# A change to a kernel

A Trainium2 kernel in Tile. Each change is traced through the code before it is run; then its result is given, and at the end why.

## The inputs

From the reference program:

~~~python
D_MODEL = 2048
BATCH = 1
SEQ = 256
DEPTH = 2
CHUNK = 64
Q_BLOCK = 128
N_MIXERS = 2
N_A = (DEPTH + 1) // 2
N_B = DEPTH // 2
SB_HEADS = 16
SB_HEAD_DIM = D_MODEL // SB_HEADS
SB_IN = 3 * SB_HEADS * SB_HEAD_DIM
DSA_HEADS = 16
DSA_KV_HEADS = 4
DSA_GROUP = DSA_HEADS // DSA_KV_HEADS
DSA_HEAD_DIM = D_MODEL // DSA_HEADS
IDX_HEADS = 16
IDX_HEAD_DIM = 64
IDX_TOPK_MAX = 256
DSA_SIZES = (DSA_HEADS * DSA_HEAD_DIM,
             DSA_KV_HEADS * DSA_HEAD_DIM,
             DSA_KV_HEADS * DSA_HEAD_DIM,
             IDX_HEADS * IDX_HEAD_DIM,
             IDX_HEAD_DIM,
             IDX_HEADS)
DSA_IN = sum(DSA_SIZES)
REL_BUCKETS = 32
REL_MAX_DIST = 128
D_FF = 4 * D_MODEL
RMS_EPS = 1e-6
kernel_name = "hybrid_stickbreak_dsa_streaming_trunk"
_drawn_inputs = setup_inputs
def setup_inputs(seed: int = 0) -> dict:
    key = jax.random.key(seed)
    ks = jax.random.split(key, 13)
    f32 = jnp.float32
    d_in = D_MODEL ** -0.5
    return {
        "x": jax.random.normal(ks[0], (BATCH, SEQ, D_MODEL), f32),
        "norm_mix": 1.0 + 0.02 * jax.random.normal(ks[1], (DEPTH, D_MODEL), f32),
        "w_in_a": jax.random.normal(ks[2], (N_A, D_MODEL, SB_IN), f32) * d_in,
        "w_out_a": jax.random.normal(ks[3], (N_A, SB_HEADS * SB_HEAD_DIM, D_MODEL), f32) * (SB_HEADS * SB_HEAD_DIM) ** -0.5,
        "w_in_b": jax.random.normal(ks[4], (N_B, D_MODEL, DSA_IN), f32) * d_in,
        "w_out_b": jax.random.normal(ks[5], (N_B, DSA_HEADS * DSA_HEAD_DIM, D_MODEL), f32) * (DSA_HEADS * DSA_HEAD_DIM) ** -0.5,
        "q_norm_b": 1.0 + 0.02 * jax.random.normal(ks[6], (N_B, DSA_HEAD_DIM), f32),
        "k_norm_b": 1.0 + 0.02 * jax.random.normal(ks[7], (N_B, DSA_HEAD_DIM), f32),
        "rel_bias": 0.5 * jax.random.normal(ks[8], (DSA_HEADS, REL_BUCKETS), f32),
        "norm_mlp": 1.0 + 0.02 * jax.random.normal(ks[9], (DEPTH, D_MODEL), f32),
        "w_up": jax.random.normal(ks[10], (DEPTH, D_MODEL, D_FF), f32) * d_in,
        "w_down": jax.random.normal(ks[11], (DEPTH, D_FF, D_MODEL), f32) * D_FF ** -0.5,
    }
def setup_inputs(seed=0):
    import zlib
    import numpy as np
    out = dict(_drawn_inputs(seed))
    spreads = {}
    factors = {'q_norm_b': 8.0, 'k_norm_b': 8.0}
    for name, (base, spread) in spreads.items():
        noise = np.random.default_rng([zlib.crc32(name.encode()), seed]).standard_normal(out[name].shape)
        drawn = base * np.exp(spread * noise) if base else spread * noise
        out[name] = __import__('jax').numpy.asarray(drawn.astype(out[name].dtype))
    for name, factor in factors.items():
        out[name] = (out[name] * factor).astype(out[name].dtype)
    return out
~~~

## The kernel

This version passes the check below. Parts that the changes do not touch are left out, as marked.

~~~python
import collections
from contextlib import ExitStack
import concourse.bass as bass
import concourse.tile as tile
from concourse import mybir
from concourse.masks import make_identity
from concourse._compat import with_exitstack
F32 = mybir.dt.float32
F32R = mybir.dt.float32r
BF16 = mybir.dt.bfloat16
AF = mybir.ActivationFunctionType
OP = mybir.AluOpType
AX = mybir.AxisListType
PSUM = bass.MemoryType.PSUM
P = 128
D = 2048
S = 256
KT = D // P
HEADS = 16
KV = 4
GRP = HEADS // KV
IDX_D = 64
FF = 4 * D
CHUNK = 64
TOPK = 64
EPS = 1e-6
SCALE = P ** -0.5
NEG = -1e38
TAKEN = -3e38
OFF = -1e30
BUCKET_FROM = list(range(8)) + [8, 12, 16, 23, 32, 46, 64, 91]
REL = 383
WT = 1024
KB = WT // 512
QB = KT // KB
RAW = 6
NEAR = 5
ORDER = "s1a . s1b s5a . s5b s6a s6b . s7a s7b s3a s3b . s2a s4a s2b s4b G0 G1 G2 G3"
DEEP = 3
ADD = lambda p, s: True
LEAD = 2
FRONT = 3
PINNED = 24
WARM = 8
SEVEN = {"a": (0, 2), "b": (1, 3)}
INNER = {"a": (0, 1), "b": (2, 3)}
STEPS = ((37, 42, 42, 44, 45, 48, 50, 59, 59),
         (45, 46, 50, 52, 52, 57, 57, 68, 68),
         (59, 61, 61, 65, 66, 79, 85, 97, 105),
         (67, 73, 75, 79, 86, 89, 90, 107, 113),
         (87, 88, 88, 90, 91, 104, 105, 117, 117),
         (92, 95, 97, 103, 106, 109, 110, 121, 121),
         (107, 112, 114, 115, 116, 118, 118, 124, 124),
# ... lines 54 to 59 stand in the diff
    "mixer": ("G0 H0 s1 G1 s3 H1 G2 s6 H2 s5 G3 s7 H3 s2 G4 H4 s4 G5 H5", dict(
        T1a=1, T2a=3, T3a=5, T4a=11, P1=5, P6=7, P5=10, P7=11)),
    "mixer2": ("G0 H0 s1a s1b s3a s5a G1 H1 s6a s3b s5b G2 s6b s2b s2a H2 s4a s4b s7a s7b G3 H3", dict(
        T1a=1, T2a=4, T3a=5, T4a=13, T1b=3, T2b=8, T3b=11, T4b=13, P1=3, P6=12, P5=17, P7=19)),
}
class Item:
    def __init__(self, src, a, b, mm):
        self.src, self.a, self.b, self.mm, self.post = src, a, b, mm, []
        self.form, self.early, self.alone, self.raw = None, [], False, None
        self.name, self.mms = "", 6 * KB
class Step:
    def __init__(self, eng, cost, f, after, before, takes, uses):
        self.eng, self.cost, self.f, self.after = eng, cost, f, list(after)
        self.before, self.takes, self.uses = list(before), takes, list(uses)
        self.next, self.end, self.slot, self.soon = [], None, None, False
        for kind, other in self.after:
            if kind == "step":
                other.next.append(self)
class Room:
    def __init__(self, ring):
        self.ring, self.users = ring, []
class Plan:
    A, V, MM = 0.965, 1.135, 0.2267
    LAT = {"A": 1.5, "V": 2.0, "S": 2.0, "P": 3.0, "PE": 0.5}
    SURE = 3.0
    CALM = 3.0
    ISSUE = {"S": 0.33, "P": 1.2}
    AHEAD = {"A": 1.2, "V": 2.0}
    def __init__(self, items, lead, bufs, raw):
        self.items, self.lead, self.bufs, self.raw = items, lead, bufs, raw
        self.steps, self.hold, self.busy = [], [], collections.defaultdict(list)
        self.start = self.deep = 0
    def step(self, eng, cost, f, after=(), before=(), takes=None, uses=()):
        s = Step(eng, cost, f, after, before, takes, uses)
        for room in s.uses:
            room.users.append(s)
        if takes is not None:
            takes.users.append(s)
        self.steps.append(s)
        return s
    def run(self, start, rings, extra=16):
        items, lead = self.items, self.lead
        n = len(items)
        at = {id(it): i for i, it in enumerate(items)}
        cost = [it.mms * self.MM + sum(c for e, c in self.busy[i] if e == "PE")
                for i, it in enumerate(items)] + [12 * self.MM] * extra
        ideal = [0.0]
        for c in cost:
            ideal.append(ideal[-1] + c)
# ... lines 109 to 128 left out
        free = {"A": ideal[start], "V": ideal[start], "S": ideal[start], "P": ideal[start], "D": ideal[start]}
        slots = {ring: [(-1.0, None)] * k for ring, k in rings.items()}
# ... lines 131 to 136 left out
        self.held = {index(a): index(b) for a, b in self.hold}
# ... lines 138 to 156 left out
        def room_free(room):
            k = min(range(len(slots[room.ring])), key=lambda k: slot_time(room.ring, k))
            t = slot_time(room.ring, k)
            return k, t
        def slot_time(ring, k):
            t, room = slots[ring][k]
            if room is None:
                return t
            if any(u.end is None for u in room.users):
                return 1e9
            return max(u.end for u in room.users)
# ... lines 168 to 195 left out
        def place(s, i, t):
# ... lines 197 to 207 left out
            out[i].append(s)
            todo.remove(s)
        for i in range(start, n + extra):
            target = min(n, i + lead + 1)
            while split_to < target:
# ... lines 213 to 230 left out
                free["A"] = hi[j] = max(free["A"], r, f) + self.A
                free["V"] = lo[j] = max(free["V"], hi[j]) + self.V
                split_to += 1
            if i + 2 >= n:
                free["A"] = max(free["A"], pe) + self.A
                free["V"] = max(free["V"], free["A"]) + self.V
# ... lines 237 to 266 left out
            for eng, c in self.busy[i]:
                if eng != "PE":
                    free[eng] = max(free[eng], pe) + c
            more = True
            while more:
                more = False
                for s in todo[:60]:
# ... lines 274 to 279 left out
                    else:
                        b = max(free[s.eng], t)
                        nxt = pe + sum(cost[i + 1:i + 1 + lead])
                        room = nxt - (self.V + (self.A if s.eng == "A" else 0)) - b - s.cost
                        soon = [c for k in range(i + 1, i + lead + 1) for e, c in self.busy[k]
                                if e == s.eng]
                        room -= sum(soon) + (self.CALM if soon else 0.0)
# ... lines 287 to 290 left out
                        if not must and (room < self.AHEAD[s.eng] or idle > 0.4
                                         and b > pe or b < landed_at + self.SURE):
                            continue
                        if must and room < -6.0:
# ... lines 295 to 310 left out
def trunk(ctx, tc, x, x_t, gains_t, w_in_a, w_out_a, w_in_b, w_in_b_end, w_out_b, rel_bias, w_up, w_down, out):
# ... lines 312 to 314 left out
    wpool = ctx.enter_context(tc.tile_pool(name="wpool", bufs=3))
    tmp = ctx.enter_context(tc.tile_pool(name="tmp", bufs=2))
# ... lines 317 to 325 left out
    def copy(o, i, scale=1.0):
        pin(act.activation(o, i, AF.Copy, scale=scale))
# ... lines 328 to 336 left out
    def load_xT(n, js=(0, 1)):
        if n % 2 == 0 and 0 in js:
            staged[n // 2] = tmp.tile([P, 4, S], F32, name="jx", bufs=3)
# ... lines 340 to 345 left out
    room = tmp.tile([P, 2 * P], F32, name="junk", bufs=1)
    onesf, trif = room[:, :P], room[:, P:]
# ... lines 348 to 361 left out
    def prep_first(n, after=None):
        r = staged[n // 2][:, 2 * (n % 2):2 * (n % 2) + 2]
        for j in range(2):
            kt = 2 * n + j
            g = gains[:, kt:kt + 1]
            copy(xT[:, kt, 0, :], r[:, j, :], scale=g)
# ... lines 368 to 374 left out
    def later(n, f, *a):
        due[clock[0] + n].append(lambda: f(*a))
    def turned(parts, whole=False):
        n = sum(part.shape[1] // P for part in parts)
        y = tmp.tile([P, 8, P], F32, name="jx", bufs=3)[:, :n, :]
        m = 0
        for part in parts:
# ... lines 382 to 395 left out
    def to_features(parts, place, then, wait=0):
        y = turned(parts)
# ... lines 398 to 405 left out
    def any_tile():
        return tmp.tile([P, 8, P], F32, name="jx", bufs=3)
# ... lines 408 to 422 left out
    def block_room(z):
        return z.rearrange("p (j h) e -> p j (h e)", j=KB)
# ... lines 425 to 442 left out
    def turn(c, col, wait, squares=0):
        parts, high, low = turn_steps(c, col)
        y = y_view(any_tile())
        for t in range(2):
            turn_in(y, 4 * t, parts[t], lambda ins: None)
# ... lines 448 to 479 left out
    def row_scale():
        m = tmp.tile([P, 2], F32, name="rs_m", bufs=1)
        dve.tensor_reduce(m, ss, axis=AX.X, op=OP.add)
# ... lines 483 to 492 left out
    def high_first(wh, wl, tokens=2):
        for parts in (((0, wh), (1, wh)), ((0, wl),)):
            for t in range(tokens):
                for j in range(KB):
                    for part, wx in parts:
                        yield (t, j, part, wx, wx is wh and (j, part) == (0, 0),
                               wx is wl and j == KB - 1)
    def tokens_out(items, key, w, r0, c0, lhs, q, done, alone=False):
        def first(wh, wl):
            acc = accp.tile([P, 2, 512], F32, name="acc")
            accs[key] = [acc[:, t, :] for t in range(2)]
            L = lhs()
# ... lines 505 to 521 left out
        if q == QB - 1 and done is not None:
            it.post.append(lambda: done(accs.pop(key)))
        items.append(it)
# ... lines 525 to 534 left out
    def side_by_side(n, parts, m=2, late=0, turns=False):
        rest = [(g, q) for g in range(m) for q in range(parts - late, parts)]
        return ([(g, q) for q in range(parts - late) for g in range(m)]
                + (sorted(rest, key=lambda gq: gq[::-1]) if turns else rest)
                + [(g, q) for g in range(m, n) for q in range(parts)])
    def out_proj(items, w, L, next_col, m, alone=False):
        for g, q in side_by_side(4, QB, m, 2, alone):
            tokens_out(items, ("wo", g), w, 0, 512 * g, L, q,
                       lambda acc, g=g: add_residual(g, next_col, acc, wait=2 * g if g < m else 0),
                       alone=alone)
    def places():
        hooks = collections.defaultdict(list)
        def at(i, f, *a):
            hooks[i].append(lambda: f(*a))
        return hooks, at
    def sums(at, where, src, s, a, b, n=0):
        st = {}
# ... lines 552 to 570 left out
        for i, step in zip(where, (whole, four, high, low)):
            at(i, step)
    def seven_products(items, at, sec, w, r0, cols, left, role, S, last=False):
# ... lines 574 to 641 left out
        def one_set(n):
            qa, qb = SEVEN[n]
            room = sec[n]
# ... lines 645 to 648 left out
            def load_y():
                keep(nc.sync.dma_start(room["Y"], block(1, qa)))
            def t1():
                room["X"] = room["new X"]()
                keep(dve.tensor_sub(room["X"], room["Y"], raw("s1")))
            def t2():
                keep(dve.tensor_sub(room["Z"], raw("s3"), room["X"]))
            def t3():
                keep(dve.tensor_sub(room["Y"], raw("s3"), room["Y"]))
            def t4():
                keep(dve.tensor_sub(room["Z"], raw("s2"), room["Z"]))
            for name, lhs, src, *to in (
                    ("s1", own(qa, 0), block(0, qa)), ("s2", own(qb, 0), block(0, qb), (0, 0)),
                    ("s3", summed(3), block(1, qb), (1, 0)), ("s4", own(qb, 1), "Z", (0, 1)),
                    ("s5", summed(0), "X"), ("s6", summed(1), "Z"), ("s7", summed(2), "Y")):
                seven[name + n] = seventh(name + n, lhs, src, *to)
            items[max(base - 8, room.get("read", 0) + 1)].early.append(load_y)
            room["read"] = base + order.index("s7" + n) - LEAD
# ... lines 667 to 670 left out
        for name in order:
            it = seven[name] if name in seven else plain("GH".index(name[0]), int(name[1]))
            it.alone = True
            items.append(it)
# ... lines 675 to 678 left out
    class Weave:
        def __init__(self, items, deep=DEEP):
            self.items = items
            self.plan = Plan(items, deep, DEEP + 1, RAW)
            self.room = {n: {} for n in "ab"}
            self.make = {n: {} for n in "ab"}
# ... lines 685 to 688 left out
        def new(self, s, name):
            if name in self.make[s]:
                self.room[s][name] = self.make[s][name]()
            return self.room[s][name]
        def order(self, pairs, tail, names=ORDER):
            for p in pairs:
                for name in names.split():
                    if name != ".":
                        self.add(p, name)
                    elif tail:
                        self.items.append(tail.pop(0))
                tail += [p.by[f"H{i}"] for i in range(4)]
            self.items.extend(tail)
        def spread(self, steps):
            for i, more in steps.items():
                self.fixed[i] += [s.f for s in more]
            for i in sorted(self.fixed):
                past = i - len(self.items) + 1
                if past <= 0:
                    self.items[i].post += self.fixed[i]
                    continue
                for f in self.fixed[i]:
                    self.items[-1].post.append(lambda past=past, f=f: later(past, f))
        def go_around(self, part, cost, last, read_after, before_next, ring="y"):
            y, z = Room(ring), Room("jx")
# ... lines 714 to 722 left out
            a = self.plan.step("V", cost, turn, last, before_next, takes=y)
# ... lines 724 to 726 left out
        def border(self, c, next_col, a, by=99):
            n = len(self.items)
            parts, high, low = turn_steps(c, next_col)
            def squares():
                for t in range(2):
                    junk = tmp.tile([P, 512], BF16, name="junk", bufs=1)
                    keep(act.activation(junk, parts[t], AF.Square, accum_out=ss[:, t, c:c + 1]))
            b, z_in, z = self.go_around(lambda: [(4 * t, parts[t]) for t in range(2)], 1.2,
                                        after(a), [], [], "jx")
            self.plan.step("A", 1.5, squares, after(a), [("mm", n + 5)])
            h = self.plan.step("A", 1.6, lambda: high(by_token(z.tile)), after(z_in), uses=[z])
            self.plan.step("V", 2.0, lambda: low(by_token(z.tile)), after(h), [("mm", n + min(4 * c, by))],
                           uses=[z])
        def out_columns(self, w, left, S, src, ready, free, rooms, order, next_col):
            items, plan = self.items, self.plan
            plan.start, plan.deep = len(items) - 1, len(items) + 9
            for g, q in side_by_side(2, QB, 2, 2):
                tokens_out(items, ("wo", g), w, 0, 512 * g, left, q, None, alone=True)
            rest = items[-4:]
            del items[-4:]
            p = Pair(self, w, 0, [1024, 1536], left, S)
            self.order([p], rest[:], order)
            def since(i):
                return [("done", items[i])] if i is not None and i > plan.start else []
            names = {"s5": "X", "s7": "Y", "s4": "Z"}
            p.rooms_free = lambda s, name: since(rooms.get(s + names[name]))
            def into(c, acc):
                for t in range(2):
                    xc = xs[:, t, c * 512:(c + 1) * 512]
                    keep(dve.tensor_add(xc, acc[t], xc))
            def of_pair(c):
                o = getattr(p, "GH"[c])
                into(2 + c, [o[:, t, :] for t in range(2)])
            outs = [plan.step("V", 1.4, lambda g=g: into(g, accs.pop(("wo", g))),
                              [("done", rest[2 * g + 1])]) for g in range(2)]
            for g in range(2):
                self.border(g, next_col, outs[g], 1)
            p.bank_free = lambda: after(outs[0])
            for i, s in enumerate("ab"):
                self.sums_from(lambda i=i: src(i), since(ready[s]), since(free.get(s)),
                               [("mm", p.by["s5" + s])], lambda part, s=s: S(s, part))
            self.sets_of(p, None)
            self.seeds(p, None)
            self.border(2, next_col, plan.step("V", 1.4, lambda: of_pair(0), ends(p, "G")), 3)
            def last():
                of_pair(1)
                turn(3, next_col, 0, 4)
            self.fixed[len(items) - 1].append(last)
        def sets_of(self, p, prior):
            plan = self.plan
            for s in p.sets:
                R, (qa, qb) = self.room[s], INNER[s]
                by_dma = self.by_dma(p, s)
                by = {k[:2]: v for k, v in p.by.items() if k[0] == "s" and k[2] == s}
                def load_y(s=s, qa=qa):
                    keep(nc.sync.dma_start(self.new(s, "Y"), p.block(1, qa)))
                def t1(s=s, R=R, by=by):
                    keep(dve.tensor_add(self.new(s, "X"), R["Y"], raws_at[id(by["s1"])]))
                def t2(s=s, R=R, by=by):
                    keep(dve.tensor_add(self.new(s, "Z"), R["X"], raws_at[id(by["s3"])]))
                def t3(R=R, qb=qb, by=by, by_dma=by_dma):
                    if by_dma:
                        keep(pool.dma_start(R["Y"], p.block(1, qb), accum_op=OP.add))
                    else:
                        keep(dve.tensor_add(R["Y"], R["Y"], raws_at[id(by["s3"])]))
                def t4(R=R, by=by):
                    keep(dve.tensor_add(R["Z"], R["Z"], raws_at[id(by["s2"])]))
# ... lines 794 to 798 left out
                one = plan.step("V", Plan.V, t1, after(y) + [("raw", by["s1"])] + free("s5"),
                                [("split", by["s5"])])
                two = plan.step("V", Plan.V, t2, after(one) + [("raw", by["s3"])] + free("s4"),
# ... lines 802 to 804 left out
                else:
                    plan.step("V", Plan.V, t3, after(one) + [("raw", by["s3"])],
                              [("split", by["s7"])])
                plan.step("V", Plan.V, t4, after(two) + [("split", by["s6"]), ("raw", by["s2"])],
                          [("split", by["s4"])])
        def seeds(self, p, prior):
# ... lines 811 to 813 left out
            def second():
                p.two = self.copy()
                keep(act.activation(p.two, p.G[:, 1, :], AF.Copy))
            def third():
                p.three = self.copy()
# ... lines 819 to 827 left out
            plan.step("A", 0.5, first, done(p, "s1" + last), needs("s6a", "s2a"))
            a = plan.step("A", 0.5, second, done(p, "s6" + last) + before, needs("s7a"))
            b = plan.step("A", 0.5, third, done(p, "s7" + last) + before, needs("s2a"))
            a = plan.step("V", 0.6, fourth, done(p, "s5" + last) + after(a) + p.bank_free(),
                          needs("s3a"))
            b = plan.step("V", 0.6, fifth, after(a, b) + done(p, "s3" + last), needs("H0"))
            p.seed = [a, b]
        def sums_of(self, a, last, first, z, place):
# ... lines 836 to 842 left out
            def parts():
                return a(), *(place(part).rearrange("p (t k) (a i) -> p t k a i", t=2, a=4)
                              for part in range(2))
            def high():
                r, h, l = parts()
                keep(act.activation(h, r, AF.Copy))
            def low():
                r, h, l = parts()
                keep(dve.tensor_sub(l, r, h.bitcast(F32)))
            b = plan.step("V", 1.36, four, last, uses=[z])
            b = plan.step("A", 0.96, high, after(b), uses=[z])
            plan.step("V", Plan.V, low, after(b), first, uses=[z])
        def sums_from(self, src, ready, free, first, place):
            t, plan = {}, self.plan
            z = Room("jx")
# ... lines 858 to 863 left out
            b = plan.step("V", Plan.V, whole, ready, takes=z)
# ... lines 865 to 876 left out
    class Pair:
        def __init__(self, weave, w, r0, cols, left, S, sets="ab", last=False):
            self.weave, self.w, self.r0, self.cols, self.left = weave, w, r0, cols, left
# ... lines 880 to 884 left out
            for s in sets:
                for name, lhs, src, to in (
                        ("s1", self.own(INNER[s][0], 0), self.block(0, INNER[s][0]), ("G", 1)),
                        ("s5", self.sum(s, 3), "X", None), ("s6", self.sum(s, 0), "Z", ("G", 1)),
                        ("s3", self.sum(s, 1), self.block(1, INNER[s][1]), ("H", 0)),
                        ("s7", self.sum(s, 2), "Y", ("G", 1)),
                        ("s2", self.own(INNER[s][1], 0), self.block(0, INNER[s][1]), ("G", 0)),
                        ("s4", self.own(INNER[s][1], 1), "Z", ("G", 1))):
# ... lines 893 to 902 left out
        def product(self, name, s, lhs, src, to):
# ... lines 904 to 915 left out
            if isinstance(src, str):
                it.form = lambda: self.weave.room[s][src]
# ... lines 918 to 943 left out
    def mlp(l, next_col):
        items = []
        weave = Weave(items)
        plan, room, fixed = weave.plan, weave.room, weave.fixed
        weave.by_dma = ADD
        weave.copy = lambda: sec["pool"].tile([P, 512], F32, name="U", bufs=2)
        weave.y_tile = lambda: sec["pool"].tile([P, 8, P], F32, name="y", bufs=1)
        sec = {}
        def begin(pl):
            sec["pool"] = pl
            sec["Sx"] = pl.tile([P, 2, 2, 4 * KB, P], F32R, name="half", bufs=3)
            for n in "ab":
                sec["Sh", n] = pl.tile([P, 2, 4 * KB, P], F32R, name="S" + n, bufs=1)
                for name in "XYZ":
                    room[n][name] = pl.tile([P, KB, 512], F32, name=name + n, bufs=1)
# ... lines 959 to 964 left out
        def pair(up, f, n, last=False):
            first = 2048 * f if up else 0
            p = Pair(weave, w_up[l] if up else w_down[l], 0 if up else 2048 * f,
# ... lines 968 to 976 left out
        for f in range(3):
            pairs.append(pair(True, f + 1, 0))
# ... lines 979 to 984 left out
        for i in range(5):
            weave.add(up0, f"G{i}", f"H{i}")
        weave.add(up0, "G5", "G6", "G7")
        weave.order(pairs, [up0.by[f"H{i}"] for i in range(5, QB)])
        def must_free(p, c):
            k = pairs.index(p) if p in pairs else -1
            if c == "G":
                return [("mm", pairs[k + 1].by["s3a"])] if k + 1 < len(pairs) else []
            return [("mm", pairs[k + 2].by["s1a"])] if k + 2 < len(pairs) else []
        def up_out(p):
            f, n = p.f, p.n
            for c in range(2):
# ... lines 997 to 999 left out
                if n == 0:
                    s = "ab"[c]
                    hold = (done(ups[3, 1], "G3") if f == 3 else done(prior, "s4a")) if prior else []
                    first = [("mm", below.by["s1" + s])]
                else:
                    hold = (done(pairs[pairs.index(prior) + 1], "s5a") if f < 3 else
                            done(prior, "s4a")) if prior else []
                    first = [("mm", below.by["G0" if c == 0 else "G2"])]
                def part(p=p, col=col):
                    return [(0, getattr(p, col).rearrange("p t e -> p (t e)"))]
                a, z_in, z = weave.go_around(part, 1.16, ends(p, col), hold, must_free(p, col))
# ... lines 1011 to 1015 left out
                def parts(z=z, k=k, f=f):
                    half = sec["half", f, k // 2]
                    hT = half[:, 4 * (k % 2):4 * (k % 2) + 4].rearrange(
                        "p k i (t q) -> p i t k q", t=2)
                    return (by_token(z.tile), *(hT[:, i].rearrange("p t k (a i) -> p t k a i", a=4)
                                                for i in range(2)))
                def high(parts=parts, f=f, k=k):
# ... lines 1023 to 1025 left out
                    r, h, l = parts()
                    keep(act.activation(h, r, AF.Copy))
                def low(parts=parts):
                    r, h, l = parts()
                    keep(dve.tensor_sub(l, r, h.bitcast(F32)))
                r = plan.step("A", 0.96, relu, after(z_in), uses=[z])
                r = plan.step("A", 0.96, square, after(r), uses=[z])
                free = []
                if prior is not None:
                    free = (done(prior, "s2b", "s4b") if n == 0 or f == 3 else
                            done(prior, "H3"))
                    if f == 3 and n == 0:
                        free = done(ups[3, 1], "H3", "s7b")
                h = plan.step("A", 0.96, high, after(r) + free, uses=[z])
                r = plan.step("V", Plan.V, low, after(h), first, uses=[z])
                if n == 0:
                    s_free = done(prior, "s3" + s, "s7" + s) if prior else []
                    weave.sums_of(lambda z=z: by_token(z.tile), after(r) + s_free,
                            [("mm", below.by["s5" + s])], z, lambda part, s=s: sec["Sh", s][:, part])
        def last_column():
            z = Room("jx")
# ... lines 1047 to 1050 left out
            b = plan.step("A", 1.6, lambda: handed["high"](by_token(z.tile)), after(b), uses=[z])
            plan.step("V", 2.1, lambda: handed["low"](by_token(z.tile)), after(b),
                      [("mm", up0.by["G6"])], uses=[z])
        def down_out(p):
            for c in range(2):
# ... lines 1056 to 1063 left out
                def finish(p=p, col=col, g=g):
                    acc = getattr(p, col)
                    parts = [acc[:, 0, :256], acc[:, 0, 256:], acc[:, 1, :256], acc[:, 1, 256:]]
                    if p.last and col == "H":
                        parts[2:] = [p.late[:, i, :256] for i in range(2)]
                    for n, part in enumerate(parts):
# ... lines 1070 to 1072 left out
                if p.last and c == 1:
                    fixed[len(items) - 2].append(lambda p=p: [
                        add_out(1, 3, i, p.H[:, 1, 256 * i:256 * i + 256]) for i in range(2)])
                    fixed[len(items) - 1].append(finish)
                    continue
                a = plan.step("V", 2.0 if final else 1.32, finish if final else into, ends(p, col),
# ... lines 1079 to 1082 left out
                weave.border(g, next_col, a)
# ... lines 1084 to 1094 left out
        for i, s in enumerate("ab"):
            weave.sums_from(lambda i=i: xT[:, 4 * i:4 * i + 4], done(up0, f"G{2 * i}"), [], [("mm", pairs[0].by["s5" + s])],
                            lambda part, i=i: sec["Sx"][:, i, part])
        up_out(up0)
        for prior, p in zip([up0] + pairs, pairs):
# ... lines 1100 to 1102 left out
            weave.sets_of(p, prior if prior.sets else None)
            weave.seeds(p, prior)
            (up_out if p.up else down_out)(p)
        fixed[10].append(stats)
        if next_col is not None:
            fixed[BIAS].append(
                lambda: bias_rows(sec["pool"].tile([P, 512 + REL], F32, name="rows", bufs=1)))
            for n in range(HEADS):
                fixed[BIAS + 14 + 2 * n].append(lambda n=n: bias_spread(n))
        weave.spread(plan.run(4, {"jx": 3, "y": 1}))
        return items, begin, plan
    def mixer_a():
        items = []
        weave = Weave(items)
        st = {}
        sec = {"a": {}, "b": {}}
        hooks, at = places()
        class Heads:
            def __getitem__(self, key):
                p, k, part, ts = key
                k = int(k)
                if k >= HEADS // 2:
                    return st["oT", 2][p, k - HEADS // 2, part, ts]
                return st["oT", k // 4][p, k % 4, part, ts]
        def begin(pl):
            st["pool"] = pl
            sec["S", "a"] = mk([P, 2, 4 * KB, P], "S", F32R, bufs=1)
            sec["S", "b"] = mk([P, 2, 4 * KB, P], "oTb", F32R, bufs=1)
            st["vs", 0] = mk([P, 2, D // 2], "vsa", bufs=1)
            two = mk([P, 4, 512], "vsb", bufs=1)
            st["oT", 0] = mk([P, HEADS // 4, 2, S], "oTa", F32R, bufs=1)
            room = mk([P, 8, 512], "oTc", bufs=1)
            sec["E"] = room[:, :4]
            sec["a"].update({
                "Y": room[:, 4:6], "Z": room[:, 6:8],
                "new X": lambda: any_tile().rearrange("p (j h) e -> p j (h e)", j=KB)})
            sec["b"].update({"Y": two[:, :2], "Z": two[:, 2:], "new X": sec["a"]["new X"]})
        def second_half():
            del sec["E"]
            sec["a"].clear()
            st["oT", 2] = mk([P, HEADS // 2, 2, S], "oTc", F32R, bufs=1)
        def values(n):
            if ("vs", n // 2) not in st:
                st["vs", n // 2] = mk([P, 2, D // 2], "vsb", bufs=1)
            return st["vs", n // 2][:, :, 512 * (n % 2):512 * (n % 2) + 512]
        def mk(shape, name, dt=F32, bufs=2):
            return st["pool"].tile(shape, dt, name=name, bufs=bufs)
        def scaled(which):
            return st["rsq"] if which == "q" else rs
        def turning(which, n, source, i):
# ... lines 1153 to 1156 left out
            def read():
                st[which, n] = mk([P, 8, P], "qk", bufs=3)
# ... lines 1159 to 1161 left out
        def single(which, n, i):
            def out():
                acc = accs.pop((which, n))
                r = None if which == "v" else tmp.tile([P, 2, 512], F32, name="jx", bufs=3)
# ... lines 1166 to 1189 left out
        def z_mm(hp):
# ... lines 1191 to 1198 left out
            z, e = st["z", hp], st["e", hp] = mk([P, 768], "z"), mk([P, 768], "e", bufs=1)
            keep(act.activation(z, acc.rearrange("p a b -> p (a b)")[:, :768], AF.Copy))
            keep(act.activation(e, z, AF.Abs))
        def log_step(hp):
            e = st["e", hp]
            keep(act.activation(e, e, AF.Exp, scale=-1.0))
            keep(act.activation(e, e, AF.Ln, bias=1.0))
# ... lines 1206 to 1214 left out
        def sp_high(hp):
            st["sph", hp] = mk([P, 768], "sph", F32R)
            keep(act.activation(st["sph", hp], st["e", hp], AF.Copy))
        def sp_low(hp):
            st["spl", hp] = mk([P, 768], "spl", F32R)
# ... lines 1220 to 1231 left out
        def a_step(hp):
            a = st["a", hp] = mk([P, 768], "a")
# ... lines 1234 to 1237 left out
        def o_mm(hp):
            if hp == HEADS // 8:
                st["oT", 1] = mk([P, HEADS // 4, 2, S], "oTb", F32R, bufs=1)
# ... lines 1241 to 1251 left out
        def of_pair(hp, part):
            part_of, k = (2, 2 * hp - 8) if hp >= 4 else (hp // 2, 2 * hp % 4)
            return st["oT", part_of][:, k:k + 2, part, :]
# ... lines 1255 to 1263 left out
        def out_rooms(heads):
            S = {}
            def half(i):
                def make():
                    if "two" not in S:
                        S["two"] = mk([P, 4, 512], "vsb", bufs=1)
                    return S["two"][:, 2 * i:2 * i + 2]
                return make
            def parts(s, part):
                if s == "a":
                    return sec["S", "a"][:, part]
                if s not in S:
                    S[s] = mk([P, 2, 4 * KB, P], "vsa", F32R, bufs=1)
                return S[s][:, part]
            weave.make["a"] = {name: lambda: block_room(mk([P, 8, P], "qk", bufs=3)) for name in "XYZ"}
            weave.make["b"] = {"X": half(0), "Y": lambda: block_room(mk([P, 8, P], "Yb", bufs=1)),
                               "Z": half(1)}
            weave.copy = lambda: mk([P, 768], "z")[:, :512]
            for hp, where in enumerate(STEPS):
                for i, work in zip(where, ATTENTION):
                    weave.plan.busy[i] += work
            weave.out_columns(
                w_out_a, lambda: heads, parts, lambda i: st["oT", i], dict(zip("ab", OUT_SUMS)), {},
                {"aX": STEPS[7][0], "aZ": STEPS[7][0], "bX": STEPS[7][7], "bZ": STEPS[7][7]}, ORDER, 32)
# ... lines 1288 to 1299 left out
                    group(*groups[0], q)
                single(*groups[0], len(items) - 1)
        for n in range(1, 8):
            at(FRONT * n - 3, prep_first, n)
        for c in range(4):
            at(2 * c, load_x, 512 * c, 512 * c + 512)
        for n, i in enumerate((3, 4, 6, 7, 8, 10, 11, 12)):
            at(i, square, n // 2, n % 2)
        at(FRONT * QB - 5, stats)
        for n, i in enumerate((13, 15)):
            sums(at, range(i, i + 4), lambda: xT, lambda n=n: sec["S", "ab"[n]],
                 lambda: sec["E"][:, 0:2],
                 lambda: sec["E"][:, 2:4].rearrange("p c (s e) -> p (c s) e", e=P), n)
        heads = Heads()
        out_rooms(heads)
        for hp, where in enumerate(STEPS):
            for i, f in zip(where, (z_mm, log_step, plus_step, sp_high, sp_low, tail_mm, a_step,
                                    o_mm, o_low)):
                at(i, f, hp)
        for i in sorted(hooks):
            items[i].post += hooks[i]
        weave.spread(weave.plan.run(weave.plan.start, {"jx": 3}))
        return items, begin, weave.plan
    bv_d = drp.tile([HEADS, P, REL], F32, name="bv_d")
    bias = {}
    def bias_rows(room):
        rb, bv = room[:, :32], room[:, 512:512 + REL]
        keep(nc.scalar.dma_start(
            rb, rel_bias.unsqueeze(1).to_broadcast([HEADS, P // HEADS, 32])))
        for k, (lo, hi) in enumerate(zip(BUCKET_FROM, BUCKET_FROM[1:] + [256])):
            pool.tensor_copy(bv[:, 256 - hi:256 - lo], rb[:, k:k + 1].to_broadcast([P, hi - lo]))
            lo, hi = max(lo, 1), min(hi, 128)
            if lo < hi:
                pool.tensor_copy(bv[:, 255 + lo:255 + hi],
                                 rb[:, 16 + k:17 + k].to_broadcast([P, hi - lo]))
        bias["rows"] = bv
    def bias_spread(n):
        to = bv_d.rearrange("h (r q) d -> (h r) q d", r=P // HEADS)[:, n, :]
# ... lines 1338 to 1343 stand in the diff
        def begin(pl):
            st["pool"] = pl
            st["oT"] = mk([P, HEADS, 2, S], "oT", F32R)
            st["qiT"] = mk([P, 2, 8, P], "w8")
            st["kiT"] = mk([P, S], "kiT")
            st["wi"] = mk([P, 2, HEADS], "wi")
            st["sc"] = mk([P, 384], "sc")
            st["mask"] = mk([P, 384], "mask")
            st["kT"] = mk([P, KV, S], "kT")
            st["vh"] = mk([P, 2, 512], "vh", F32R)
            st["vl"] = mk([P, 2, 512], "vl", F32R)
            st["gqk"] = mk([P, 1], "gqk")
            dve.tensor_mul(st["gqk"], gains[:, 64:65], gains[:, 65:66])
        TOKS = (slice(0, P), slice(P, 384))
        def stats():
            row_scale()
            st["RS"] = mk([P, S], "RS")
            row_scale_wide(st["RS"])
        def qi_done(s, acc):
            to_features(acc, lambda: st["qiT"][:, s], None)
        def ki_part(q):
            def mm(wh, wl):
                if q == 0:
                    accs["ki"] = accp.tile([P, 2, 512], F32, name="acc")
                acc = accs["ki"]
                for j in range(8):
                    k = 8 * q + j
                    pe.matmul(acc[:80, 0, :], wh[:, j, :], xT[:, k, :, :], start=(k == 0), stop=False)
                    pe.matmul(acc[:80, 0, 0:S], wl[:, j, :], xT[:, k, 0, :], start=False,
                              stop=(k == KT - 1))
            return Item(w_in_b_end[q].rearrange("p (a c) -> p a c", a=8), 8, 80, mm)
        def ki_done():
            acc = accs.pop("ki")
            c = tmp.tile([P, S], F32, name="kc", bufs=1)
            u = tmp.tile([P, S], F32, name="ku", bufs=1)
            copy(c[:80, :], acc[:80, 0, S:])
            dve.tensor_add(u[:80, :], acc[:80, 0, :S], c[:80, :])
            kiT = st["kiT"]
# ... lines 1382 to 1394 left out
        def score_step(m):
# ... lines 1396 to 1403 left out
            rl = mk([P, 2, 384], "rl")
            act.activation(rl, ps[:, :, :384], AF.Relu)
            for i in range(2):
                h, r = 2 * m + i, rl[:, i, :]
# ... lines 1408 to 1417 left out
        def top_step():
            for cs in TOKS:
                m8 = mk([P, 8], "m8", bufs=2)
# ... lines 1421 to 1425 left out
        def bias_load(n):
            b = st["bias", n] = mk([P, GRP, 384], "bias", bufs=2)
# ... lines 1428 to 1431 left out
        def bias_mask(n, h):
            b = st["bias", n][:, h:h + 2]
            keep(
                dve.tensor_tensor(b, b, st["mask"].unsqueeze(1).to_broadcast([P, 2, 384]), op=OP.add))
        def normed(acc):
            r = mk([P, 2, GRP, P], "nr")
# ... lines 1438 to 1452 left out
        def k_done(acc):
            r = normed(acc)
            def scaled(z):
                keep(act.activation(st["kT"].rearrange("p n (t q) -> p t n q", t=2),
# ... lines 1457 to 1459 left out
        def q_tile(n):
            st["qT", n] = mk([P, 8, P], "qTb")
# ... lines 1462 to 1469 left out
        def q_turn(n):
            r, qT = st.pop("qn"), q_tile(n)
            for t in range(2):
# ... lines 1473 to 1475 left out
                copy(qT[:, GRP * t:GRP * (t + 1), :], ps)
        def v_done(acc):
            for t in range(2):
                copy(st["vh"][:, t, :], acc[t], scale=rs[:, t:t + 1])
# ... lines 1480 to 1483 left out
        def logits_step(n):
            qT, kT, b = st.pop(("qT", n)), st["kT"], st.pop(("bias", n))
            l = mk([P, GRP * 384], "w8")
# ... lines 1487 to 1489 left out
            for t, lo, hi in ((0, 0, GRP), (1, 0, GRP // 2), (1, GRP // 2, GRP)):
# ... lines 1491 to 1493 left out
                for h in range(lo, hi):
                    pe.matmul(ps[:, h - lo, :], qT[:, GRP * t + h, :], kT[:, n, 0:w],
                              start=True, stop=True)
                dve.scalar_tensor_tensor(lt[:, hs], ps, SCALE, b[:, hs, cs], op0=OP.mult, op1=OP.add)
                dve.tensor_reduce(mx[:, t, hs], lt[:, hs], axis=AX.X, op=OP.max, negate=True)
                for h in range(lo, hi):
                    act.activation(lt[:, h], lt[:, h], AF.Exp, bias=mx[:, t, h:h + 1],
                                   accum_out=sm[:, t, h:h + 1])
                dve.reciprocal(sm[:, t, hs], sm[:, t, hs])
                dve.tensor_mul(lt[:, hs], lt[:, hs],
                               sm[:, t, hs].unsqueeze(2).to_broadcast([P, hi - lo, w]))
        def turn_step(n):
            l = st.pop(("p", n))
            if n < 2:
                def low():
                    ph, pl = st["pT", n]
                    keep(dve.tensor_sub(pl, pl.bitcast(F32), ph.bitcast(F32)))
                def high(z):
                    ph, pl = st["pT", n]
                    keep(act.activation(ph, pl.bitcast(F32), AF.Copy))
                    later(1, low)
                def first():
                    st["pT", n] = mk([P, 12, P], "ph", F32R), mk([P, 12, P], "pl", F32R)
                    return st["pT", n][1].bitcast(F32)[:, :4]
                to_features([l[:, :512]], first, None)
                to_features([l[:, 512:1024], l[:, 1024:]],
                            lambda: st["pT", n][1].bitcast(F32)[:, 4:], high)
                return
            ph, pl = st["pT", n] = [mk([P, 12, P], name, F32R) for name in ("ph", "pl")]
            for c in range(3):
                ps = auxp.tile([P, GRP, P], F32, name="aux")
                for h in range(GRP):
                    k = P * h if c == 0 else 512 + 256 * h + P * (c - 1)
                    pe.transpose(ps[:, h, :], l[:, k:k + P], ident)
                copy(by_keys(ph, c), ps)
                dve.tensor_sub(by_keys(pl, c), ps, by_keys(ph, c).bitcast(F32))
        def o_step(n):
            ph, pl = st.pop(("pT", n))
            vh, vl, oT = st["vh"], st["vl"], st["oT"]
            ns = slice(n * P, (n + 1) * P)
            for t, parts in ((0, ((0, 0),)), (1, ((0, 1), (1, 2)))):
                ps = auxp.tile([P, GRP, P], F32, name="aux")
                flat = ps.rearrange("p h t -> p (h t)")
                for i, (s, c) in enumerate(parts):
                    last = i == len(parts) - 1
                    pe.matmul(flat, vh[:, s, ns], by_keys(ph, c), start=(i == 0), stop=False)
                    pe.matmul(flat, vh[:, s, ns], by_keys(pl, c), start=False, stop=False)
                    pe.matmul(flat, vl[:, s, ns], by_keys(ph, c), start=False, stop=last)
# ... lines 1542 to 1547 stand in the diff
        items[10].post.append(stats)
        items += [ki_part(0), ki_part(1)]
        items[-1].post.append(ki_done)
        k0 = len(items)
        for q in range(QB):
            tokens_out(items, "k", w_in_b, 0, 2048, lambda: xT, q, k_done)
        for n in (0, 1, 2, "v", 3):
            for q in range(QB):
                if n == "v":
                    tokens_out(items, "v", w_in_b, 0, 2560, lambda: xT, q, v_done)
# ... lines 1558 to 1564 stand in the diff
        for m, d in enumerate((6, 6, 8, 8, 10, 10, 12, 12)):
            at(k0 + d, score_step, m)
        at(k0 + 13, admit)
        for r in range(TOPK // 8):
            at(k0 + 14 + r // 2, top_step)
        at(k0 + 18, mask_step)
        for n, j in enumerate((34, 42, 50, 58)):
            at(j, bias_load, n)
# ... lines 1573 to 1583 stand in the diff
    n = 0
    for its, begin, *far in sections:
        first[n], sizes[n] = begin, len(its)
        if far:
            plans[n] = far[0]
        n += len(its)
    parts = {}
    def parts_of(i):
        return [slice(0, 1), slice(1, KB)] if i < LEAD else [slice(0, items[i].a)]
    def load(i):
        if i < len(items) and items[i].src is not None:
            it = items[i]
            raws[i] = wpool.tile([P, WT], F32, name="wraw", bufs=RAW)[:, :it.a * it.b].rearrange(
                "p (a b) -> p a b", a=it.a)
            raws_at[id(it)] = raws[i]
            for a in parts_of(i):
                pin(nc.sync.dma_start(raws[i][:, a], it.src[:, a]))
                if i == 0 and a.start == 0:
                    load_xT(0, (1,))
            if i % FRONT == 2 and i < 7 * FRONT:
                load_xT(i // FRONT + 1)
    def split(i, a=slice(None)):
        if i < len(items):
            it = items[i]
            raw = raws[i] if it.form is None else it.form()
            if it.form is None and a.stop in (None, it.a):
                raws.pop(i)
            if i not in parts:
                parts[i] = [wpool.tile([P, WT], F32R, name=name, bufs=DEEP + 1)[:, :it.a * it.b].rearrange(
                    "p (a b) -> p a b", a=it.a) for name in ("wh", "wl")]
            wh, wl = parts[i]
            order = keep if it.alone else pin
            order(act.activation(wh[:, a], raw[:, a], AF.Copy))
            order(dve.tensor_sub(wl[:, a], raw[:, a], wh[:, a].bitcast(F32)))
            it.raw = raw
    upto = {"split": LEAD, "load": LEAD + NEAR}
    def ahead(i):
        sec = max(n for n in first if n <= i)
        end = sec + sizes[sec]
# ... lines 1623 to 1647 left out
    for i, it in enumerate(items):
# ... lines 1649 to 1659 left out
        it.mm(*parts.pop(i))
# ... lines 1661 to 1665 left out
_INS = ["x", "x_t", "gains_t", "w_in_a", "w_out_a", "w_in_b", "w_in_b_end", "w_out_b", "rel_bias", "w_up", "w_down"]
_OUTS = [((1, 256, 2048), "float32")]
def kernel(**inputs):
# ... lines 1669 to 1684 left out
    for name in ("w_in_a", "w_out_a", "w_in_b", "w_out_b"):
# ... lines 1686 to 1689 left out
    for name in _INS:
        a = np.ascontiguousarray(inputs[name])
        arrays[f"in_{name}_dram"] = a
        args.append(nc.dram_tensor(f"in_{name}_dram", a.shape, mybir.dt.from_np(a.dtype),
                                   kind="ExternalInput").ap())
    for i, (shape, dtype) in enumerate(_OUTS):
        args.append(nc.dram_tensor(f"out_{i}_dram", shape, mybir.dt.from_np(np.dtype(dtype)),
# ... lines 1697 to 1701 left out
~~~

## The check

Each version is built for the chip and then run in the instruction-level simulator with its race detector on. The run must end, and the outputs must be finite and agree with the reference within bounds. A version can fail by a data race, a semaphore race, a deadlock, NaN or inf, wrong values, a read of memory that it has not written, or a refusal by the build. The simulator fills memory that was never written with NaN and refuses most reads of bytes that still belong to an earlier tile. Tile gives a tile its slot at its first write; tiles of one tag take their slots in the order in which the code first writes them, while other ready work may be reordered; a deadlock over slots is found when the kernel is built.

## Change 1, to the kernel above

~~~diff
--- before.py
+++ after.py
@@ -54,6 +54,7 @@
          (116, 116, 116, 117, 120, 121, 123, 125, 125))
 ATTENTION = ([("PE", 1.3), ("A", 1.5)], [("A", 1.5)], [("V", 0.9)], [("A", 0.75)], [("V", 0.85)],
              [("PE", 1.2)], [("V", 0.9), ("A", 0.75)], [("PE", 1.3), ("A", 0.55)], [("V", 0.6)])
+ORDER_B = "s1a s1b s5a . s5b . s6a s6b . s7a s7b . s3a s3b s2a s4a s2b s4b G0 G1 G2 G3"
 OUT_SUMS = (118, 119)
 BIAS = 60
 ROLES = {
@@ -1338,6 +1339,7 @@
         keep(nc.scalar.dma_start(to, bias["rows"]))
     def mixer_b():
         items = []
+        weave = Weave(items)
         st = {}
         def mk(shape, name, dt=F32, bufs=1):
             return st["pool"].tile(shape, dt, name=name, bufs=bufs)
@@ -1542,6 +1544,29 @@
                 oh = oT[:, GRP * n:GRP * (n + 1), 0, t * P:(t + 1) * P]
                 copy(oh, ps)
                 dve.tensor_sub(oT[:, GRP * n:GRP * (n + 1), 1, t * P:(t + 1) * P], ps, oh.bitcast(F32))
+        def out_rooms():
+            S, u = {}, []
+            def parts(s, part):
+                if s not in S:
+                    if s == "a":
+                        both = mk([P, 2, 4 * KB, P], "w8", F32R)
+                        S[s] = [both[:, i] for i in range(2)]
+                    else:
+                        S[s] = [mk([P, 4 * KB, P], "bias", F32R, bufs=2) for i in range(2)]
+                return S[s][part]
+            def copy():
+                u.append(mk([P, 512], "U") if len(u) % 2 else mk([P, 2, 384], "rl").rearrange(
+                    "p a b -> p (a b)")[:, :512])
+                return u[-1]
+            def room(name):
+                return lambda: block_room(mk([P, 8, P], name))
+            weave.make["a"] = {"X": room("kT"), "Y": room("qTb"), "Z": room("ph")}
+            weave.make["b"] = {"X": room("X"), "Y": room("nr"), "Z": room("pl")}
+            weave.copy = copy
+            weave.out_columns(
+                w_out_b, lambda: st["oT"], parts, lambda i: st["oT"][:, 4 * i:4 * i + 4],
+                {"a": 60, "b": 69}, {"a": 76, "b": 71},
+                {"aX": 71, "aY": 71, "aZ": 79, "bX": None, "bY": 68, "bZ": 79}, ORDER_B, 48)
         for s, q in side_by_side(2, QB):
             tokens_out(items, ("qi", s), w_in_b, 0, 3072 + 512 * s, lambda: xT, q,
                        lambda acc, s=s: qi_done(s, acc))
@@ -1558,7 +1583,7 @@
                 else:
                     tokens_out(items, ("q", n), w_in_b, 0, 512 * n, lambda: xT, q,
                                lambda acc, n=n: q_done(n, acc))
-        out_proj(items, w_out_b, lambda: st["oT"], 48, 3)
+        out_rooms()
         def at(i, f, *a):
             items[i].post.append(lambda: f(*a))
         at(k0 + 1, wi_step)
@@ -1573,11 +1598,17 @@
             at(j + 4, bias_mask, n, 0)
             at(j + 6, bias_mask, n, 2)
         at(68, q_turn, 3)
-        for f, where in ((logits_step, (44, 52, 60, 71)), (turn_step, (48, 56, 70, 76)),
-                         (o_step, (60, 69, 73, 79))):
+        for (f, where), work in zip(
+                ((logits_step, (44, 52, 60, 71)), (turn_step, (48, 56, 70, 76)),
+                 (o_step, (60, 69, 73, 79))),
+                ([("PE", 2.2), ("V", 5.3), ("A", 3.5)], [("PE", 1.3), ("A", 1.6), ("V", 1.8)],
+                 [("PE", 2.1), ("A", 1.1), ("V", 1.2)])):
             for n, i in enumerate(where):
                 at(i, f, n)
-        return items, begin
+                weave.plan.busy[i] += work
+        weave.plan.busy[68] += [("PE", 0.9), ("A", 1.1)]
+        weave.spread(weave.plan.run(weave.plan.start, {"jx": 3}))
+        return items, begin, weave.plan
     sections = [mixer_a(), mlp(0, 16), mixer_b(), mlp(1, None)]
     items = [it for sec in sections for it in sec[0]]
     first, sizes, plans = {}, {}, {}
~~~

### Trace

1. The diff, in order.
 - Adds `ORDER_B`, with four dots.
 - `mixer_b` gets `weave = Weave(items)`.
 - New `out_rooms` puts sums and block rooms on tags `w8`, `bias`, `kT`, `qTb`, `ph`, `nr`, `pl`, `rl` and new tags `X`, `U`. It calls `out_columns` on `w_out_b`.
 - `out_proj(..., 48, 3)` goes away in favour of `out_rooms()`.
 - The hooks of `logits_step`, `turn_step` and `o_step` keep their places, and their work is added to `plan.busy`.
 - `weave.spread(plan.run(...))` is added, and the plan is returned.

2. Item numbers. QB = 16 // 2 = 8. `qi` takes 0..15, `ki` 16 and 17, so k0 = 18. k takes 18..25, q0 26..33, q1 34..41, q2 42..49, v 50..57 and q3 58..65. `plan.start = len(items) - 1` = 65. `side_by_side(2, 8, 2, 2)` gives twelve alternating items at 66..77 and four that go to `rest`. The pair then runs s1a 78, s1b 79, s5a 80, rest0 81, s5b 82, rest1 83, s6a 84, s6b 85, rest2 86, s7a 87, s7b 88, rest3 89, s3a 90, s3b 91, s2a 92, s4a 93, s2b 94, s4b 95, G0..G3 96..99, H0..H3 100..103. Four dots match four entries of `rest`.

3. Are the heads written before a product reads them? Column q uses k tiles 2q and 2q+1. Items 66..69 read heads 0..3, written by `o_step(0)` at 60. Items 70..73 read 4..7, written at 69. Items 74..77 read 8..11, written at 73. rest0 at 81 is the first to read 12..15, written at 79. Every post precedes its reader. Four Strassen blocks of KB tiles cover heads 0..7, and G0..G3 the other eight, consistent with `st["oT", i]` in `mixer_a`.

4. Sums. Set a reads `oT[:, 0:4]`; ready 60 is not above 65, so `since` gives no wait, and the heads are in fact already issued. Set b reads `oT[:, 4:8]` and waits for item 69, where `o_step(1)` writes both parts in one call. The hook entered `items[69].post` before `spread` appended, so it comes first.

5. Does `S["a"]` on `w8` take a slot still wanted? Its bytes are 2*8*128*4 = 8192, the size of `qiT`. The last `l` is made by `logits_step(3)` at 71 and read by `turn_step(3)` at 76; n = 3 takes the immediate branch, with no `later`. Free 76 matches. The mm of s5a at 80 leaves posts 76..79 for the last steps.

6. `S["b"]` makes two `bias` tiles of 4096 bytes with bufs=2, under the 6144 of the bias tiles. They replace bias 2 and 3. Bias 3 is last read in `logits_step(3)` at 71, and free is 71. The list index `S[s][part]` gives [P, 8, P], the same as `sec["S", "a"][:, part]`.

7. Rooms, each [P, 8, P] = 4096 bytes.
 - `kT`: last read by `logits_step(3)` at 71; aX 71.
 - `qTb`: written by `q_turn(3)` at 68, read at 71; aY 71.
 - `ph` and `pl`: last read by `o_step(3)` at 79; aZ and bZ 79.
 - `nr`: filled by q3's `normed` at 65, popped by `q_turn` at 68; bY 68.
 - `X`: new, so None is right.
 The gate of `load_y` is in lines left out. The printed name table maps s7 to Y and the caller supplies aY and bY, so nothing printed shows it missing.

8. Does Z arrive late for s6a? `t2` may follow post 79, and s6a at 84 is split about three items ahead. It also needs the raw block of s3a at 90, six items on instead of five. Only sourced items take a raw slot: 78, 79, 81, 83, 86, 89, then 90 reuses the slot of 78, and 91 that of 79. Raw 78 is released by its split and `t1` of a, due before the split of s5a; raw 79 by `t1` of b, before the split of s5b. aX allows post 71, so neither waits on s3a. No cycle appears. `t4` needs raw 92, which reuses the slot of 81, split well earlier.

9. PSUM. The old form kept three `acc` tiles open (m=3). Now wo0, wo1 and G are open, then H after wo0 leaves. `outs[0]` follows rest1 at 83, while `fourth` carries `p.bank_free()` and is due before s3a at 90. wo1 leaves after rest3 at 89. The remaining attention steps print `auxp` tiles, not `accp`. The live count stays three.

10. Seeds. `second` follows s6b (85) before s7a (87); `third` follows s7b (88) before s2a (92); `fourth` follows s5b (82) before s3a (90); `fifth` follows s3b (91) before H0 (100). All directions agree with the new order. `copy` gives first the `rl` view, then `U`. `rl` was last filled at 30; 768 floats flatten and cut to 512. The inner `copy` is local to `out_rooms`, so the attention code keeps the outer one.

11. The ring `jx` = 3 in the plan. After 65 the hooks printed in `mixer_b` use PE transposes for n = 2 and 3, so no unseen `jx` tile breaks the count. `items += [...]` works in place, so the Weave holds the same list. `busy` is a defaultdict of lists, filled before `run`.

12. Space. Growth is X 4096 and U 2048 bytes. The printed `mixer_b` tags then come to about 98 KiB: oT 32, w8 8, bias 12, ph and pl 12, kT, vh, vl, nr, qTb and X 24, rl 3, U 2 and small ones. `mlp` holds 48 + 16 + 24 + 4 + 4 + 3.5 = 99.5 KiB in the same position. Hidden `mixer_b` tags prevent a full total, but nothing shows an overflow.

13. Arithmetic. Could `w_out_b` differ in layout or sign from `w_out_a`? `t1` to `t4` add where `seven_products` subtracts. The signs live in left-out lines; the host loop names `w_out_a` and `w_out_b` together. The columns [1024, 1536] come from `out_columns` itself. The last column ends in `turn(3, next_col, 0, 4)`, with 48 the value passed before, and the border turns columns 0..2.

14. Weighing. The riskiest new accesses are the reused tags, above all `ph` for Z of set a, closed by `"aZ": 79` against `o_step` at 79, and `w8`, closed by free 76 against `turn_step` at 76. No fault follows from the printed lines; the residue is pool space and the hidden gate of `load_y`. The forecast is a pass.

Verdict before the run: it passes the check (chance of passing: 77 in 100).

### Result

The version passed the check.

## Why change 1 passed

A near version deadlocked:

~~~text
DeadlockException: Deadlock detected!
Tile wraw_10949 (needed by I-10950, InstDMACopy from kernel.py::1628) is waiting for a slot of tag 'wraw' (without tag= or offset=, a tile's tag is its name) of pool 'wpool' (bufs=6); all of that tag's slots are held by wraw_10721, wraw_10772, wraw_10774, wraw_10796, wraw_10816, wraw_10904.
Tile w8_10862 (needed by I-10885, InstTensorTensor from kernel.py::852) is waiting for a slot of tag 'w8' (without tag= or offset=, a tile's tag is its name) of pool 'section498' (bufs=1); all of that tag's slots are held by w8_10861.
[cut]
~~~

From that version to this one:

~~~diff
--- before.py
+++ after.py
@@ -1549,6 +1549,9 @@
             def parts(s, part):
                 if s not in S:
-                    S[s] = [mk([P, 2, 4 * KB, P], "w8", F32R)[:, i] for i in range(2)] if s == "a" else [
-                        mk([P, 4 * KB, P], "bias", F32R, bufs=2) for i in range(2)]
+                    if s == "a":
+                        both = mk([P, 2, 4 * KB, P], "w8", F32R)
+                        S[s] = [both[:, i] for i in range(2)]
+                    else:
+                        S[s] = [mk([P, 4 * KB, P], "bias", F32R, bufs=2) for i in range(2)]
                 return S[s][part]
             def copy():
~~~

Set a's sum is the fragile place. Its high and low parts both live on tag `w8`, whose `mk` default gives bufs=1. The passing line `both = mk([P, 2, 4 * KB, P], "w8", F32R)` makes one tile, and `S[s] = [both[:, i] for i in range(2)]` cuts two views from it. One slot, 2\*8\*128\*4 = 8192 bytes, therefore holds both parts. `turn_step(3)` at 76, the last reader of the previous `w8` tile, matches the given free 76.

The near version put `mk(...)` inside the comprehension, so it ran twice: two full tiles on one slot, each used by half. The message names exactly these. `w8_10862` waits while `w8_10861` holds the only slot. The waiting InstTensorTensor from kernel.py::852 fits `low` in `sums_of`, which writes the second part; `high` had already written the first.

The first tile is likely freed only after the set's summed products, and these also need the low part, so neither moves. The full `wraw` ring is likely the same stall seen from the weight loads. The slot rule comes from the message: a tile waits when all slots of its tag are held.

Set b makes two tiles as well, but its `bias` tag has bufs=2, each tile is 4096 bytes, and free 71 covers `logits_step(3)`.

On a chip. No chip run of this version is shown, and a pass in the simulator leaves that open.

The trace in hindsight. Step 5 came nearest: it matched the size 8192 and free 76 against `turn_step(3)`, but never counted how many `w8` tiles `parts` creates, and that count separates this version from the deadlocked one. Step 6 did count two `bias` tiles against bufs=2. Steps 9 and 10 close PSUM and seed order, though the `ps` of `logits_step` and the size of `accp` are not printed.

Steps 7, 12 and 13 left open the gate of `load_y`, the pool space and the signs of the sums. The pass settles these for the simulator and the build only. Step 8 rightly found no cycle in the raw ring, in items 90, 91 and 92 against 78, 79 and 81.

To carry over. When a kernel re-homes a multi-part buffer on an old tag, count how many times the tile call runs against that tag's bufs: views of one tile need one slot, while a tile call inside a comprehension needs one per trip if all parts live together.
